# A change to a kernel

A Trainium2 kernel in raw Bass. Each change is traced through the code before it is run; then its result is given, and at the end why.

## The inputs

From the reference program:

~~~python
D_MODEL = 1024
BATCH = 1
SEQ = 256
DEPTH = 1
MLA_HEADS = 8
MLA_Q_RANK = 384
MLA_KV_RANK = 256
MLA_NOPE_DIM = 128
MLA_ROPE_DIM = 64
MLA_V_DIM = D_MODEL // MLA_HEADS
ROPE_THETA = 10000.0
Q_BLOCK = 128
DIL_GROUPS = ((128, 1), (512, 4), (2048, 16))
DIL_HEADS = 8
DIL_HEAD_DIM = D_MODEL // DIL_HEADS
N_DIL_HEADS = len(DIL_GROUPS) * DIL_HEADS
REL_BUCKETS = 32
REL_MAX_DIST = 1024
N_EXPERTS = 16
EC_CAPACITY_FACTOR = 2
D_FF_EXPERT = 2 * D_MODEL
N_BRANCHES = 2
NORM_EPS = 1e-6
NEG_INF = -1e30
COLS_DIL = len(DIL_GROUPS) * 3 * DIL_HEADS * DIL_HEAD_DIM
SPLIT_SIZES = (MLA_Q_RANK, MLA_KV_RANK, MLA_ROPE_DIM, COLS_DIL, N_BRANCHES * D_MODEL)
D_IN = sum(SPLIT_SIZES)
DEPTH_2 = 2
N_MIXERS = 2
N_SSD_LAYERS = (DEPTH_2 + N_MIXERS - 1) // N_MIXERS
N_LRU_LAYERS = DEPTH_2 // N_MIXERS
SSD_EXPAND = 2
SSD_D_INNER = SSD_EXPAND * D_MODEL
SSD_HEADDIM = 64
SSD_HEADS = SSD_D_INNER // SSD_HEADDIM
SSD_GROUPS = 4
SSD_HPG = SSD_HEADS // SSD_GROUPS
SSD_D_STATE = 128
def setup_inputs(seed=0):
    out = dict(first_inputs(seed))
    for name, value in second_inputs(seed + 1).items():
        if name != "x":
            out[name + "_2"] = value
    return out
def setup_inputs(seed=0):
    import zlib
    import numpy as np
    out = dict(_drawn_inputs(seed))
    spreads = {}
    factors = {'g_norm_mix': 6.433,
     'g_q_lat': 8.0,
     'g_kv_lat': 8.0,
     'g_norm_ffn': 3.61,
     'ssd_conv_b_2': 3.615,
     'lru_b_in_2': 2.698,
     'lru_conv_b_2': 2.911,
     'lru_b_gx_2': 26.328,
     'lru_b_ga_2': 46.653,
     'lru_b_out_2': 3.82,
     'ffn_conv_b_2': 4.27}
    for name, (base, spread) in spreads.items():
        noise = np.random.default_rng([zlib.crc32(name.encode()), seed]).standard_normal(out[name].shape)
        drawn = base * np.exp(spread * noise) if base else spread * noise
        out[name] = __import__('jax').numpy.asarray(drawn.astype(out[name].dtype))
    for name, factor in factors.items():
        out[name] = (out[name] * factor).astype(out[name].dtype)
    return out
~~~

## The kernel

This version passes the check below. Parts that the changes do not touch are left out, as marked.

~~~python
from contextlib import ExitStack
import concourse.bass as bass
from concourse import mybir
F32 = mybir.dt.float32
BF16 = mybir.dt.bfloat16
I32 = mybir.dt.int32
ALU = mybir.AluOpType
ACT = mybir.ActivationFunctionType
AX = mybir.AxisListType
P = 128
T = 256
TC = T // P
D = 1024
KD = D // P
# ... lines 15 to 24 left out
DIL_SCALE = 128.0 ** -0.5
# ... lines 26 to 34 left out
SSD_IN, SSD_H, SSD_G = 2048, 32, 4
NZ, NX = 16, 24
# ... lines 37 to 51 left out
def column_map():
    at, pieces, tile = {}, [], 0
# ... lines 54 to 66 left out
    return at, pieces, tile
COL, PIECES, N_TILES = column_map()
EARLY = len(ROW_TILES[0])
CONST = {"ident": (0, 128), "tri": (128, 128), "ones": (256, 128), "after": (384, 128),
         "rot": (512, 128), "iota": (640, 256), "freq": (896, 1), "eps": (897, 1), "token": (898, 1),
         "same_expert": (899, 16), "bucket_row": (915, 1)}
N_CONST = 916
RING_A, RING_MOE, RING_TAIL = 4, 9, 6
SLOT = 4096
MOE_SLOT = (4, 5, 1, 2, 6, 7, 8, 3, 0)
# ... lines 77 to 83 stand in the diff
    out = ["ada"] * 4 + ["mla_in"] * 2 + ["gates", "uq", "uq", "ukv"] + ["gates"] * 3
    for j in range(18):
        out.append("dil")
        if ada_after(j) is not None:
# ... lines 88 to 93 left out
class Stream:
    def __init__(self):
        self.pos, self.slots, self.need, self.frees, self.incs, self.first = {}, {}, {}, {}, {}, {}
# ... lines 97 to 134 left out
ST = Stream()
# ... lines 136 to 146 left out
def proj_done(sems, used, t):
    name, j, _, is_last = A_TILES[t]
    if is_last:
        return used, ST.pos[name][j] + 1
    return sems["pj_ps"], sum(not x[3] for x in A_TILES[:t + 1])
TILES = {"ssd_z": [4] * 4, "ssd_x": [4] * 6, "lru_in": [4] * 5, "lru_g": [NL]}
def tile_done(sems, used, sem, phases, t):
    plain = 0
    for name in phases:
        for j, n in enumerate(TILES[name]):
            if t < n:
                if t == n - 1:
                    return used, ST.first[name] + j + 1
                return sems[sem], plain + t + 1
            t -= n
            plain += n - 1
# ... lines 163 to 169 stand in the diff
             ("ssd2", 4, 512), ("ssd3", 4, 512), ("mix_post0", 8, D), ("ffn_pre0", 8, D),
             ("ffn_post0", 8, D), ("mix_pre1", 8, D), ("mix_post1", 8, D), ("ffn_pre1", 8, D),
             ("ffn_post1", 8, D)]
    out, done = {}, 0
# ... lines 174 to 178 left out
NORM = norm_list()
SEMS = ["x_loaded", "pos_loaded", "bias_in", "const_loaded", "early_loaded", "small_loaded", "router_in",
        "rows_t", "cols_ready", "x_t", "x_ready", "cond_ready", "ada_row", "ada_col", "mod_ready",
        "pos_chain", "rope_ready", "pos_done", "bias_hot", "bias_dve", "bias_fold", "near_ready", "far_t", "far_bt", "far_ps", "far_hot", "far_out", "far_ready", "sq_ready", "ss_ps",
        "std_ready", "rstd_ready", "h_ready", "h1_act", "h1_dve", "pj_ps", "pj_ev", "rot_ps", "rope_tmp", "rope_out",
        "s_ps", "s_read", "max_chain", "nmx_ready", "p_exp", "rden_ready", "p_norm", "pt_ps", "pt_ev",
        "o_ps", "o_ev", "o_read", "g_ready", "oa_gated", "mix_tmp", "mix_ready", "x1_ps", "x_new", "h2_part",
        "wr_zero", "lgt_ps", "lgt_ev", "lg_ps", "rt_chain", "nrmx_ready", "lg_exp", "aff_ready", "aft_ps",
        "h2t_ps", "h2t_ready", "diag_ready", "selb_ps", "sel_ready", "gi_in", "gi_ps", "gi_ready",
# ... lines 188 to 194 stand in the diff
        "zb_ready"]
def program(nc, A, out):
    with ExitStack() as ctx:
        def sb(name, n, dt=F32):
            return ctx.enter_context(nc.sbuf_tensor(name, [P, n], dt))
        s = {n: ctx.enter_context(nc.semaphore(n)) for n in SEMS}
        slot_in = [ctx.enter_context(nc.semaphore(f"slot_in{i}")) for i in range(RING_MOE)]
        used = ctx.enter_context(nc.semaphore("used"))
# ... lines 203 to 205 left out
        xT_ = sb("xT", KD * T)
        hT_ = sb("hT", KD * T)
        so_ = sb("so", 2 * KD * T)
# ... lines 209 to 211 left out
        zb = sb("zb", P, BF16)
        PS = ctx.enter_context(nc.psum_tensor("PS", [P, 8, 512], F32))
# ... lines 214 to 216 left out
        ident, ones, tri, after, rot = (cst(n) for n in ("ident", "ones", "tri", "after", "rot"))
        tri_ones = const[:, 128:384]
        iota, freq, eps, token, same_expert, bucket_row = (
            cst(n) for n in ("iota", "freq", "eps", "token", "same_expert", "bucket_row"))
        sq_, oa_ = so_[:, 0:KD * T], so_[:, KD * T:2 * KD * T]
        xT, hT, sq, oaT = (t.rearrange("p (k t) -> p k t", t=T) for t in (xT_[:, :], hT_[:, :], sq_, oa_))
        mixT = sq
        def slot(i, k, n, base=0):
            return arena[:, i * SLOT + base:i * SLOT + base + k * n].rearrange("p (k n) -> p k n", n=n)
        def view(tile, at, k, n):
            return tile[:, at:at + k * n].rearrange("p (k n) -> p k n", n=n)
# ... lines 228 to 233 left out
        dskip = tiny[:, 256:272]
        dtb, alog = tiny[:, 272:304], tiny[:, 304:336]
        dt_, da, dts, dtz, dtw = (view(tiny, 336 + 64 * i, 2, 32) for i in range(5))
# ... lines 237 to 281 left out
        comb = so_[:, :].rearrange("p (e t) -> p e t", t=T)
        h2tok = view(arena, MISC, 2, D)
        sel = view(arena, MISC + 2048, 2, 512)
        ye = arena[:, MISC + 3072:MISC + 4096]
        diag = arena[0:16, MISC + 4096:MISC + 4608]
        htr, sg, hd = (hT_[:, 512 * i:512 * i + 512] for i in range(3))
        xe = hT_[:, 1536:1792]
        big = arena[:, S6:S6 + 17408]
        zs, xbc = view(big, 0, NZ, T), view(big, 4096, NX, T)
# ... lines 291 to 298 stand in the diff
        fgl = [big[:, 4112 + T * i:4112 + T * i + T] for i in range(4)]
        fam = view(big, 5136, 8, T)
        xout = view(big, 8192, 2, D)
        perm = "p (l a r) -> p r a l"
# ... lines 303 to 319 left out
        ssd_w_in, ssd_w_out = krows(A["ssd_w_in_2"][0]), krows(A["ssd_w_out_2"][0])
# ... lines 321 to 330 left out
        def _(sp):
            def load(name, j, dst, src):
                if ST.frees[name][j]:
                    sp.wait_ge(used, ST.frees[name][j])
                sp.dma_start(dst, src).then_inc(slot_in[ST.slots[name][j]], 16)
            def at(name, j, k, n, base=0):
                return slot(ST.slots[name][j], k, n, base)
# ... lines 338 to 374 left out
            def expert_panel(e, j, r):
                si = MOE_SLOT[r]
                if j < 8:
                    src = (w_gate, w_up)[j // 4][:, bass.ds(e, 1), 2 * (j % 4):2 * (j % 4) + 2, :].rearrange("p o k n -> p (o k) n")
                    dst = slot(si, 2, 2048)
                else:
                    src = w_down[:, bass.ds(4 * e + j - 8, 1), :, :].rearrange("p o k n -> p (o k) n")
                    dst = slot(si, 4, D)
                sp.dma_start(dst, src).then_inc(slot_in[si], 16)
# ... lines 384 to 393 left out
            for q in range(1, RING_MOE):
                phys = MOE_SLOT[q]
                if phys < RING_A:
                    sp.wait_ge(used, ST.moe_frees[q])
                elif phys == 5:
# ... lines 399 to 403 left out
            with sp.Fori(0, 5) as i:
                for v in range(36):
                    sp.wait_ge(used, 36 * i + p0 + v + 1)
                    expert_panel(3 * i + (9 + v) // 12, (9 + v) % 12, v % RING_MOE)
# ... lines 408 to 418 stand in the diff
                up, down = krows(A["ffn_w_up_2"][layer]), krows(A["ffn_w_down_2"][layer])
                q0 = ST.first[name]
                def part(i, j):
                    b, kind = 2 * i + j // 3, j % 3
                    if kind < 2:
                        sp.dma_start(slot(TAIL_SLOT[j], 8, 512), up[:, :, bass.ds(512 * b + kind * D_FF, 512)]
                                     ).then_inc(slot_in[TAIL_SLOT[j]], 16)
                    else:
                        sp.dma_start(slot(TAIL_SLOT[j], 4, D), down[:, bass.ds(4 * b - 4, 4), :]).then_inc(slot_in[TAIL_SLOT[j]], 16)
                for j in (0, 1, 3, 4, 5):
                    if ST.frees[name][j]:
                        sp.wait_ge(used, ST.frees[name][j])
                    part(0, j)
                with sp.Fori(1, 4) as i:
                    for j in range(6):
                        sp.wait_ge(used, q0 + 6 * i + j - 5)
                        part(i, j)
                sp.wait_ge(used, q0 + 19)
                sp.dma_start(slot(TAIL_SLOT[0], 4, D), down[:, 28:32, :]).then_inc(slot_in[TAIL_SLOT[0]], 16)
# ... lines 438 to 442 left out
            sp.dma_start(slot(g, NL, P, NL * P), lru_ga).then_inc(slot_in[g], 16)
# ... lines 444 to 450 left out
            sp.wait_ge(s["out_stored"], 16 * TC)
        @block.gpsimd
        def _(pool):
            pool.memset(zb[:, :], 0.0).then_inc(s["zb_ready"], 1)
            pool.memset(wr[:, :, N_EXP:32], 0.0).then_inc(s["wr_zero"], 1)
            pool.wait_ge(s["x_new"], 16)
            pool.memset(pads[:, :, 0:3], 0.0).then_inc(s["pads_zero"], 1)
# ... lines 458 to 465 left out
        def _(act):
# ... lines 467 to 476 left out
            def cols_copy(b, tiles):
                for t in tiles:
                    n = used_rows(t)
                    ins = act.activation(cols[:, P * t:P * t + n], PS[:, b, P * (t % 4):P * (t % 4) + n], ACT.Copy)
# ... lines 481 to 488 left out
            def squares(name, src, ready, dst=sq, bias_col=None):
                for p in range((NORM[name][1] + 1) // 2):
                    if ready:
                        sem, v = ready(p)
                        act.wait_ge(s[sem], v)
                    n = min(2, NORM[name][1] - 2 * p)
                    if bias_col is None:
                        ins = act.activation(dst[:, 2 * p:2 * p + n, :], src(p, n), ACT.Square)
                    else:
                        for u in range(n):
                            c = bias_col + 2 * p + u
                            ins = act.activation(dst[:, 2 * p + u, :], src(p, n)[:, u, :], ACT.Square,
                                                 bias=cols[:, c:c + 1])
                    ins.then_inc(s["sq_ready"], 1)
            def root(name):
                i, _, width, _ = NORM[name]
                act.wait_ge(s["ss_ps"], i + 1)
                if i:
                    act.wait_ge(s["rstd_ready"], i)
                act.activation(stdt[:, :], PS[:, norm_bank(name), 0:T], ACT.Sqrt, bias=eps,
                               scale=1.0 / width).then_inc(s["std_ready"], 1)
            def norm_act(name, src, ready, first=(), bias_col=None):
                for sem, v in first:
                    act.wait_ge(s[sem], v)
                act.wait_ge(s["ss_ps"], NORM[name][0])
                squares(name, src, ready, sq, bias_col)
                root(name)
# ... lines 516 to 570 left out
            def exps(a):
# ... lines 572 to 575 left out
                for c in range(TC):
                    src = PS[:, 2 * (a % 2), T * c:T * c + T] if a < 8 else prob[a % 2][:, c, :]
# ... lines 578 to 630 left out
            for k in range(KD):
                act.wait_ge(s["h2_part"], k // 2 + 1)
                act.activation(hT[:, k, :], hT[:, k, :], ACT.Identity, bias=mod[:, 24 + k:25 + k],
                               scale=A2[:, k:k + 1]).then_inc(s["h_ready"], 1)
            act.activation(tiny[:, 119:120], eps, ACT.Exp)
            act.wait_ge(s["lgt_ps"], 1)
            act.activation(lgT, PS[:, 0, 0:T], ACT.Copy).then_inc(s["lgt_ev"], 1)
            def token_copy(b):
                act.wait_ge(s["h2t_ps"], b + 1)
                act.activation(h2tok[:, b // 2, :].rearrange("p (k m) -> p m k", k=KD)[:, 64 * (b % 2):64 * (b % 2) + 64, :],
                               PS[:, 4 + b, :].rearrange("p (m k) -> p m k", k=KD),
                               ACT.Copy).then_inc(s["h2t_ready"], 1)
# ... lines 643 to 650 left out
            def expert_act(e):
                act.wait_ge(s["xg_ps"], e + 1)
                act.activation(xe, PS[:, 0, 0:T], ACT.Copy).then_inc(s["xe_ev"], 1)
                act.wait_ge(used, p0 + 12 * e + 4)
                act.wait_ge(s["hd_done"], e + 1)
                act.activation(sg, PS[:, 1, :], ACT.Silu).then_inc(s["sg_done"], 1)
                act.wait_ge(s["ht_ps"], e + 1)
                act.activation(htr, PS[:, 3, :], ACT.Copy).then_inc(s["ht_ev"], 1)
                act.wait_ge(used, p0 + 12 * e + 12)
                act.activation(ye[:, 0:512], PS[:, 4, :], ACT.Copy).then_inc(s["ye_a"], 1)
            expert_act(0)
            with act.Fori(1, N_EXP) as e:
                expert_act(e)
# ... lines 664 to 695 stand in the diff
                up0, pz = 32 * layer, 1 + 4 + (5 * layer)
                act.wait_ge(s["pads_zero"], pz)
                with act.Fori(0, 4) as i:
                    for u in range(8):
# ... lines 700 to 703 left out
                        else:
                            act.wait_ge(used, q0 + 6 * i + 3 * fb + 2)
                        act.wait_ge(s["conv_done"], n + 1)
                        act.activation(fpad[nt][:, :, 2:2 + T],
                                       PS[:, nt, :].rearrange("p (a b) -> p a b", a=2),
                                       ACT.Copy).then_inc(s["up_ev"], 1)
# ... lines 710 to 714 left out
            act.activation(lam_b, lam_b, ACT.Exp, scale=-1.0).then_inc(s["lam_act"], 1)
# ... lines 716 to 719 left out
            for t in range(NL):
                act.wait_ge(*tile_done(s, used, "ly_ps", ["lru_in"], t))
# ... lines 722 to 724 left out
            for t in range(NL, 2 * NL):
                act.wait_ge(*tile_done(s, used, "ly_ps", ["lru_in"], t))
# ... lines 727 to 731 left out
            for h in range(NL):
                act.wait_ge(*tile_done(s, used, "lg_gate_ps", ["lru_g"], h))
# ... lines 734 to 756 left out
        def _(pe):
            def arrived(name, j):
                pe.wait_ge(slot_in[ST.slots[name][j]], ST.need[name][j])
            def tile(dst, pairs, last_sem=None, inc=1, norm=None):
                dsts = dst if isinstance(dst, list) else [dst]
                n = len(pairs) // len(dsts)
                for i, (l, r) in enumerate(pairs):
                    if norm:
                        pe.wait_ge(s["h_ready"], NORM[norm][3] + i + 1)
                    mm = pe.matmul(dsts[i // n], l, r, start=(i % n == 0), stop=(i % n == n - 1))
                if last_sem is not None:
                    mm.then_inc(last_sem, inc)
                return mm
# ... lines 770 to 777 left out
            def norm_pe(name):
                pe.wait_ge(s["std_ready"], NORM[name][0])
                square_sum(name, sq)
# ... lines 781 to 999 left out
            for q in range(4):
                a0 = 8 + 2 * q
                for i in range(9):
# ... lines 1003 to 1017 left out
                    if p % 2:
                        j = ada_after(p // 2)
                        if j is not None:
                            ada_rows(j)
                        if p // 2 == 4:
                            ada_turn(1)
# ... lines 1024 to 1039 stand in the diff
                for (name, j), chunks, moving, waits in parts:
                    arrived(name, j)
                    w = slot(ST.slots[name][j], 4, D)
                    for k in range(chunks):
                        for sem, v in waits(k):
                            pe.wait_ge(sem, v)
                        for n in range(KD):
                            mm = pe.matmul(PS[:, 4 + n // 2, T * (n % 2):T * (n % 2) + T], w[:, k, P * n:P * n + P],
                                           moving(k), start=False, stop=False, skip_group_check=True)
                    mm.then_inc(used, ST.incs[name][j])
                close_rows()
            def out_mm(k, n):
                w = slot(ST.slots["out"][k // 4], 4, D)
                return pe.matmul(PS[:, 4 + n // 2, T * (n % 2):T * (n % 2) + T], w[:, k % 4, P * n:P * n + P],
                                 mixT[:, k, :], start=False, stop=False, skip_group_check=True)
# ... lines 1055 to 1059 left out
            for k in range(6):
# ... lines 1061 to 1065 left out
                if k == 3:
                    mm.then_inc(used, ST.incs["out"][0])
# ... lines 1068 to 1070 left out
            for b in range(4):
# ... lines 1072 to 1074 left out
                if b == 3:
                    mm.then_inc(used, ST.incs["out"][1])
                close_bank(b).then_inc(s["x1_ps"], 1)
# ... lines 1078 to 1080 left out
            hr = NORM["ffn1"][3]
            pe.wait_ge(s["router_in"], 16)
            pe.wait_ge(s["wr_zero"], 1)
            for k in range(KD):
                pe.wait_ge(s["h_ready"], hr + k + 1)
                g = k % 4
                mm = pe.matmul(PS[32 * g:32 * g + 32, 0, 0:T], wr[:, k, :], hT[:, k, :], start=(k < 4), stop=(k >= 4),
                               skip_group_check=True)
# ... lines 1089 to 1115 left out
            def expert(e, v0, rounds, first):
# ... lines 1117 to 1142 left out
                for pi in range(4):
# ... lines 1144 to 1150 left out
                    mm.then_inc(used, 1)
# ... lines 1152 to 1168 left out
            norm_pe("final")
            norm_pe("mix_pre0")
            def panel_tiles(name, j, todo, ps_sem, norm=None):
                arrived(name, j)
                for n, (dst, pairs, waits) in enumerate(todo):
                    for sem, v in waits:
                        pe.wait_ge(sem, v)
                    if n < len(todo) - 1:
# ... lines 1177 to 1249 stand in the diff
                pe.wait_ge(s["std_ready"], NORM[norm][0] + 1)
                for b in range(4):
                    pe.matmul(PS[:, 4 + b, :], zb[0:1, 0:P], zb[0:1, 0:1].broadcast_to([1, 512]), start=True, stop=False,
                              skip_group_check=True)
                def up_block(i, fb, more):
                    for half in range(2):
                        j = 3 * fb + half
                        pe.wait_ge(slot_in[TAIL_SLOT[j]], ST.need[name][j] + 16 * i)
                        for n in range(4):
# ... lines 1259 to 1261 left out
                            for k in range(KD):
                                if not more and n == half == 0:
                                    pe.wait_ge(s["h_ready"], hr + k + 1)
# ... lines 1265 to 1269 left out
                        mm.then_inc(used, ST.incs[name][1] if not more and half else 1)
                def down_block(i, fb, j, loads):
# ... lines 1272 to 1278 left out
                    mm.then_inc(used, 1)
# ... lines 1280 to 1298 left out
                panel_tiles("lru_in", j, [
                    (PS[:, n, 0:T], [(w[:, k, P * n:P * n + P], hT[:, k, :]) for k in range(KD)],
                     [(s["ly_ready"], 4 * j + n - 3)] if j else []) for n in range(4)], s["ly_ps"],
                    None if j else "mix_pre1")
# ... lines 1303 to 1330 left out
        def _(dve):
# ... lines 1332 to 1336 left out
            def ts(o, i, a, b, f, g=None):
                if g is None:
                    return dve.tensor_scalar(o, i, a, None, f)
                return dve.tensor_scalar(o, i, a, b, f, g)
            def stt(o, i, a, j, f, g, **kw):
                return dve.scalar_tensor_tensor(out=o, in0=i, scalar=a, in1=j, op0=f, op1=g, **kw)
            def tt(o, a, b, f):
                return dve.tensor_tensor(o, a, b, f)
# ... lines 1345 to 1398 left out
            def bias_add(n, part=None):
# ... lines 1400 to 1406 left out
                at = 0
                for g in range(2):
                    for h in heads:
# ... lines 1410 to 1412 left out
                        if n % N_BUCKETS:
                            ins = stt(o, hot, value, o, ALU.mult, ALU.add)
                        elif g == 0:
                            ins = stt(o, hot, value, dmask[:, :, 0:T], ALU.mult, ALU.add)
                        else:
                            ins = ts(o, hot, value, None, ALU.mult)
# ... lines 1419 to 1421 left out
            def bias_fold(h0):
                dve.wait_ge(s["bias_dve"], N_BUCKETS * (h0 // 4 + 1))
                dve.wait_ge(s["far_ready"], 1)
                for h in range(h0, h0 + 4):
                    for c in range(TC):
                        third = far[:, c, h, :].rearrange("p (o j) -> p o j", o=1).broadcast_to([P, 8, 16])
                        ins = tt(bias[h][:, c, T + P:512].rearrange("p (b j) -> p b j", j=16),
                                 dmask[:, c, T + P:512].rearrange("p (b j) -> p b j", j=16), third, ALU.add)
                link("bias_fold", ins)
                for h in range(h0, h0 + 4):
                    ins = tt(bias[h][:, :, T + 64:T + P], bias[h][:, :, T:T + 64], dmask[:, :, T + 64:T + P], ALU.add)
                link("bias_fold", ins)
                for h in range(h0, h0 + 4):
                    ins = tt(bias[h][:, :, T:T + 64], bias[h][:, :, T:T + 64], dmask[:, :, T:T + 64], ALU.add)
# ... lines 1436 to 1440 left out
            def modulation(g):
                dve.wait_ge(s["ada_col"], g + 1)
                src = PS[:, 7, :].rearrange("p (n q r) -> p q n r", n=4, r=32)[:, :, :, 0]
                b0 = COL["b_ada"] + 16 * g
# ... lines 1445 to 1461 left out
            def norm_dve(name, src, dst, gain, wait=()):
                i, chunks, width, base = NORM[name]
                dve.wait_ge(s["h_ready"], base)
                for sem, v in wait:
                    dve.wait_ge(s[sem], v)
                rms(name)
                for k in range(chunks):
                    stt(dst(k), src(k), gain(k), rstd[:, :], ALU.mult, ALU.mult).then_inc(s["h_ready"], 1)
# ... lines 1470 to 1491 left out
            def max_part(a):
# ... lines 1493 to 1501 left out
                for c in range(TC):
                    ins = stt(p[:, c, :], PS[:, 2 * (a % 2) + c, :], DIL_SCALE, bias[a - 8][:, c, :], ALU.mult, ALU.add)
# ... lines 1504 to 1507 left out
            def norm_part(a):
# ... lines 1509 to 1512 left out
                for c in range(TC):
                    ins = ts(prob[a % 2][:, c, 0:w], prob[a % 2][:, c, 0:w], rden[:, a % 2, c:c + 1], None, ALU.mult)
# ... lines 1515 to 1575 left out
            for c in range(TC):
                ins = ts(aff[:, c, :], lg[:, c, :], rrec[:, c:c + 1], None, ALU.mult)
# ... lines 1578 to 1619 left out
            def gain_of(name, off=0):
                return lambda k: cols[:, COL[name] + off + k:COL[name] + off + k + 1]
            i, chunks, width, base = NORM["final"]
# ... lines 1623 to 1643 left out
            def log1p_series(z, y, w, sem):
                link(sem, ts(z, y, 2.0, None, ALU.add))
                link(sem, dve.reciprocal(z, z))
                link(sem, tt(z, z, y, ALU.mult))
                link(sem, tt(y, z, z, ALU.mult))
                link(sem, ts(w, y, 1.0 / 17, 1.0 / 15, ALU.mult, ALU.add))
                for n in (13, 11, 9, 7, 5, 3, 1):
                    link(sem, tt(w, w, y, ALU.mult))
                    link(sem, ts(w, w, 1.0 / n, None, ALU.add))
                link(sem, tt(w, w, z, ALU.mult))
                link(sem, ts(w, w, 2.0, None, ALU.mult))
            dc = "dt_chain"
            dve.wait_ge(used, ST.first["ssd_dt"] + 1)
            for c in range(TC):
                link(dc, tt(dts[:, c, :], PS[:, 4, 32 * c:32 * c + 32], dtb, ALU.add))
            stt(dtz, dts, -1.0, dts, ALU.mult, ALU.min).then_inc(s["dt_ready"], 1)
            dve.wait_ge(s["dt_act"], 2)
            log1p_series(dt_, dtz, dtw, dc)
            link(dc, ts(dts, dts, 0.0, None, ALU.max))
# ... lines 1663 to 1717 stand in the diff
                        ts(hT[:, k, :], src, bias(k), gain(k), ALU.add, ALU.mult).then_inc(s["m_ev"], 1)
                rms(name)
                dve.wait_ge(s["m_ev"], 8 * (rows_done - 1))
                both = rstd[:, :].rearrange("p (o t) -> p o t", o=1).broadcast_to([P, 2, T])
                for p in range(4):
                    tt(hT[:, 2 * p:2 * p + 2, :], hT[:, 2 * p:2 * p + 2, :], both, ALU.mult).then_inc(s["h_ready"], 2)
                    dve.wait_ge(s["h_ready"], base + 2 * p + 2)
                    tt(xT[:, 2 * p:2 * p + 2, :], xT[:, 2 * p:2 * p + 2, :], hT[:, 2 * p:2 * p + 2, :],
                       ALU.add).then_inc(s["x_new"], 2)
            def ffn_dve(name, layer):
# ... lines 1728 to 1731 left out
                with dve.Fori(0, 4) as i:
                    for u in range(9):
                        if u < 8:
# ... lines 1735 to 1738 left out
                            for half in range(2):
                                def col(base, ft=ft, half=half):
                                    return cols[:, bass.ds(ft + base + 32 * half, 1)]
                                o, src = fcv[nt][:, half, :], fpad[nt][:, half, :]
# ... lines 1743 to 1861 left out
~~~

## The check

Each version is built for the chip and then run in the instruction-level simulator with its race detector on. The run must end, and the outputs must be finite and agree with the reference within bounds. A version can fail by a data race, a semaphore race, a deadlock, NaN or inf, wrong values, a read of memory that it has not written, or a refusal by the build. The simulator fills memory that was never written with NaN and refuses most reads of bytes that still belong to an earlier tile. The race detector takes semaphore waits and drains, with what follows from them, as order. Queue order serves between TensorE's matmuls and transposes, except in the row-tile case below; on another engine it does not order a compute instruction's write after an earlier compute instruction's read, whatever the distance. It also counts as data races, when nothing orders them, two engines on one PSUM bank and 32-partition quadrant, reads included; two matmuls from different row tiles of one tiling mode into one bank and quadrant; and two Pool instructions in which different Q7 cores both read or both write the same 16 partitions, the cores being counted from each operand's start partition. A wait on an engine's compute instruction covers its earlier compute instructions. Most reads of SBUF or PSUM bytes last written under another tensor's name are refused, padding included.

## Change 1, to the kernel above

~~~diff
--- before.py
+++ after.py
@@ -77,7 +77,7 @@
 TAIL_SLOT = (2, 3, 0, 4, 5, 1)
 N_MISC = 8688
 N_PANELS = 12 * N_EXP
-TAIL = [("ssd_z", 4), ("ssd_dt", 1), ("ssd_x", 6), ("ssd_out", 4), ("ffn0", 25), ("lru_in", 5),
+TAIL = [("ssd_dt", 1), ("ssd_x", 6), ("ssd_z", 4), ("ssd_out", 4), ("ffn0", 25), ("lru_in", 5),
         ("lru_g", 1), ("lru_out", 3), ("ffn1", 25)]
 LOOPED = ("ffn0", "ffn1")
 def early_stream():
@@ -163,7 +163,9 @@
     raise AssertionError(phases)
 PIECE0 = {}
 def norm_bank(name):
-    return 3 if "post" in name or name in ("lat_q", "ffn1") else 7
+    if name == "ssd3":
+        return 4
+    return 3 if "post" in name and name != "mix_post0" or name in ("lat_q", "ffn1", "ssd0", "ssd1", "ssd2") else 7
 def norm_list():
     order = [("mix1", 8, D), ("lat_q", 3, Q_RANK), ("lat_kv", 2, KV_RANK), ("ffn1", 8, D),
              ("final", 8, D), ("mix_pre0", 8, D), ("ssd0", 4, 512), ("ssd1", 4, 512),
@@ -188,7 +190,8 @@
         "comb_ready", "xg_ps", "xe_ev", "sg_done", "hd_done", "ht_ps", "ht_ev", "ye_a", "ye_b", "y_ps", "y_acc",
         "row_ps", "z_ps", "z_ready", "xc_ev",
         "cv_chain", "cv_done", "xbc_ready", "dt_chain", "dt_act", "dt_ready", "xst_ps", "xdt_ready",
-        "cb_ps", "cb_ready", "td_ready", "d_ps", "e_ready", "m_ready", "yh_ps", "yg_tmp", "yg_ready",
+        "cb_ps", "cb_ready", "da_ready", "cs_ps", "cs_ready", "d_ps", "d_ready", "e_ready", "m_ready", "yh_ps", "yg_tmp",
+        "zs_ready", "yg_ready",
         "m_ev", "up_ps", "up_ev", "conv_tmp", "conv_g", "conv_done", "gelu_done", "am_ready", "ly_ps",
         "ly_ready", "lcv_chain", "lcv_done", "lg_gate_ps", "lsig", "lam_chain", "lam_act", "lam_ready",
         "la_act", "lb_chain", "lb_sqrt", "lh_ready", "out_ps", "out_ev", "out_stored", "pads_zero",
@@ -291,8 +294,9 @@
         xdt = view(big, 10240, 2, SSD_IN)
         cb = view(big, 14336, SSD_G, 384)
         pads = view(big, 15872, 4, 259)
-        td = [sq_[:, 384 * i:384 * i + 384] for i in range(4)]
-        em = [oa_[:, 384 * i:384 * i + 384] for i in range(3)]
+        em = [view(so_, 1024 + 768 * i, 2, 384) for i in range(3)]
+        csT, da2 = so_[0:64, 3328:3584], view(so_, 3584, 2, 64)
+        cs = view(so_, 3712, 2, SSD_H)
         yb, xb, gx, ga, la, lt = (view(big, 2560 * i, NL, T) for i in range(6))
         fpad = [view(big, 516 * i, 2, 258) for i in range(4)]
         fcv = [view(big, 2064 + 512 * i, 2, T) for i in range(4)]
@@ -408,11 +412,11 @@
             for q in range(N_PANELS - 3, N_PANELS):
                 sp.wait_ge(used, p0 + q - RING_MOE + 1)
                 expert_panel(q // 12, q % 12, q % RING_MOE)
-            for j in range(4):
-                load("ssd_z", j, at("ssd_z", j, 8, 512), ssd_w_in[:, :, 512 * j:512 * j + 512])
             load("ssd_dt", 0, at("ssd_dt", 0, 8, 32), ssd_w_in[:, :, 5120:5152])
             for j in range(6):
                 load("ssd_x", j, at("ssd_x", j, 8, 512), ssd_w_in[:, :, 512 * j + 2048:512 * j + 2560])
+            for j in range(4):
+                load("ssd_z", j, at("ssd_z", j, 8, 512), ssd_w_in[:, :, 512 * j:512 * j + 512])
             for j in range(4):
                 load("ssd_out", j, at("ssd_out", j, 4, D), ssd_w_out[:, 4 * j:4 * j + 4, :])
             def ffn_stream(name, layer):
@@ -664,32 +668,48 @@
             norm_act("final", x_piece, lambda p: ("y_acc", 8 * (N_EXP - 1) + 2 * p + 2))
             norm_act("mix_pre0", x_piece, x_at(16))
             act.wait_ge(s["pads_zero"], 1)
-            for t in range(NZ):
-                act.wait_ge(*tile_done(s, used, "z_ps", ["ssd_z"], t))
-                act.activation(zs[:, t, :], PS[:, t % 4, 0:T], ACT.Silu).then_inc(s["z_ready"], 1)
             act.wait_ge(s["dt_ready"], 1)
             act.activation(dtz, dtz, ACT.Exp).then_inc(s["dt_act"], 1)
             act.activation(alog, alog, ACT.Exp).then_inc(s["dt_act"], 1)
+            def conv_silu(t):
+                act.wait_ge(s["cv_done"], t + 1)
+                act.activation(xbc[:, t, :], xbc[:, t, :], ACT.Silu).then_inc(s["xbc_ready"], 1)
             for t in range(NX):
-                act.wait_ge(*tile_done(s, used, "z_ps", ["ssd_z", "ssd_x"], NZ + t))
+                act.wait_ge(*tile_done(s, used, "z_ps", ["ssd_x"], t))
                 if t >= 4:
                     act.wait_ge(s["cv_done"], t - 3)
-                act.activation(pads[:, t % 4, 3:3 + T], PS[:, t % 4, 0:T], ACT.Copy).then_inc(s["xc_ev"], 1)
+                act.activation(pads[:, t % 4, 3:3 + T], PS[:, t % 3, 0:T], ACT.Copy).then_inc(s["xc_ev"], 1)
                 if t >= 1:
-                    act.wait_ge(s["cv_done"], t)
-                    act.activation(xbc[:, t - 1, :], xbc[:, t - 1, :], ACT.Silu).then_inc(s["xbc_ready"], 1)
-            act.wait_ge(s["cv_done"], NX)
-            act.activation(xbc[:, NX - 1, :], xbc[:, NX - 1, :], ACT.Silu).then_inc(s["xbc_ready"], 1)
-            for h in range(SSD_H):
-                act.wait_ge(s["d_ps"], h + 1)
-                if h >= 3:
-                    act.wait_ge(s["yh_ps"], h - 2)
-                act.activation(em[h % 3], PS[:, 4 + h % 3, 0:384], ACT.Exp).then_inc(s["e_ready"], 1)
-            for g in range(SSD_G):
-                norm_act(f"ssd{g}", lambda p, n, g=g: zs[:, 4 * g + 2 * p:4 * g + 2 * p + 2, :],
-                         lambda p, g=g: ("yg_ready", 4 * g + 2 * p + 2))
+                    conv_silu(t - 1)
+            conv_silu(NX - 1)
+            def z_copy(t):
+                act.wait_ge(*tile_done(s, used, "z_ps", ["ssd_x", "ssd_z"], NX + t))
+                act.activation(zs[:, t, :], PS[:, t % 3, 0:T], ACT.Copy).then_inc(s["z_ready"], 1)
+            def group_squares(g):
+                act.wait_ge(s["ss_ps"], NORM[f"ssd{g}"][0])
+                squares(f"ssd{g}", lambda p, n: zs[:, 4 * g + 2 * p:4 * g + 2 * p + 2, :],
+                        lambda p: ("yg_ready", 4 * g + 2 * p + 2))
+            z_copy(0)
+            for i in range(NZ):
+                act.wait_ge(s["d_ready"], i + 1)
+                act.activation(em[i % 3], em[i % 3], ACT.Exp).then_inc(s["e_ready"], 1)
+                if i % 4 == 3 and i >= 7:
+                    group_squares(i // 4 - 1)
+                if i + 1 < NZ:
+                    z_copy(i + 1)
+                if i % 4 == 2:
+                    g = i // 4
+                    act.wait_ge(s["z_ready"], 4 * g + 4)
+                    act.activation(zs[:, 4 * g:4 * g + 4, :], zs[:, 4 * g:4 * g + 4, :], ACT.Silu
+                                   ).then_inc(s["zs_ready"], 1)
+                if i % 4 == 0 and i >= 8:
+                    root(f"ssd{i // 4 - 2}")
+            root("ssd2")
+            group_squares(3)
+            root("ssd3")
             def post_act(name, bias_col=None, rows_done=0):
-                norm_act(name, lambda p, n: PS[:, 4 + p, :].rearrange("p (a b) -> p a b", a=2), None,
+                b0 = 0 if name == "mix_post0" else 4
+                norm_act(name, lambda p, n: PS[:, b0 + p, :].rearrange("p (a b) -> p a b", a=2), None,
                          [("row_ps", rows_done - 1)], bias_col)
             def ffn_act(name, layer):
                 q0 = ST.first[name]
@@ -1024,16 +1044,16 @@
                         if p // 2 == 9:
                             ada_turn(2)
             dil_turn(15)
-            def open_rows():
+            def open_rows(b0=4):
+                for b in range(b0, b0 + 4):
+                    pe.matmul(PS[:, b, :], zb[0:1, 0:P], zb[0:1, 0:1].broadcast_to([1, 512]), start=True, stop=False,
+                              skip_group_check=True)
+            def close_bank(b, b0=4):
+                return pe.matmul(PS[:, b0 + b, :], zb[0:1, 0:P], zb[0:1, 0:1].broadcast_to([1, 512]), start=False,
+                                 stop=True, skip_group_check=True)
+            def close_rows(b0=4):
                 for b in range(4):
-                    pe.matmul(PS[:, 4 + b, :], zb[0:1, 0:P], zb[0:1, 0:1].broadcast_to([1, 512]), start=True, stop=False,
-                              skip_group_check=True)
-            def close_bank(b):
-                return pe.matmul(PS[:, 4 + b, :], zb[0:1, 0:P], zb[0:1, 0:1].broadcast_to([1, 512]), start=False,
-                                 stop=True, skip_group_check=True)
-            def close_rows():
-                for b in range(4):
-                    mm = close_bank(b)
+                    mm = close_bank(b, b0)
                 mm.then_inc(s["row_ps"], 1)
             def row_product(parts, n_row):
                 open_rows()
@@ -1177,73 +1197,110 @@
                         tile(dst, pairs, ps_sem, norm=norm if n == 0 else None)
                     else:
                         tile(dst, pairs, used, ST.incs[name][j])
-            for j in range(4):
-                w = slot(ST.slots["ssd_z"][j], 8, 512)
-                panel_tiles("ssd_z", j, [
-                    (PS[:, n, 0:T], [(w[:, k, P * n:P * n + P], hT[:, k, :]) for k in range(KD)],
-                     [(s["z_ready"], 4 * j + n - 3)] if j else []) for n in range(4)], s["z_ps"],
-                    None if j else "mix_pre0")
             w = slot(ST.slots["ssd_dt"][0], 8, 32)
             arrived("ssd_dt", 0)
             for c in range(TC):
-                mm = tile(PS[:, 4, 32 * c:32 * c + 32], [(hT[:, k, P * c:P * c + P], w[:, k, :]) for k in range(KD)])
+                mm = tile(PS[:, 4, 32 * c:32 * c + 32], [(hT[:, k, P * c:P * c + P], w[:, k, :]) for k in range(KD)],
+                          norm=None if c else "mix_pre0")
             mm.then_inc(used, ST.incs["ssd_dt"][0])
+            def ssd_tile(t):
+                name, j = ("ssd_x", t // 4) if t < NX else ("ssd_z", (t - NX) // 4)
+                if t % 4 == 0:
+                    arrived(name, j)
+                if 3 <= t < NX + 3:
+                    pe.wait_ge(s["xc_ev"], t - 2)
+                elif t >= NX + 3:
+                    pe.wait_ge(s["z_ready"], t - 2 - NX)
+                w = slot(ST.slots[name][j], 8, 512)
+                mm = tile(PS[:, t % 3, 0:T], [(w[:, k, P * (t % 4):P * (t % 4) + P], hT[:, k, :]) for k in range(KD)])
+                if t % 4 == 3:
+                    mm.then_inc(used, ST.incs[name][j])
+                else:
+                    mm.then_inc(s["z_ps"], 1)
+            def x_turn(q):
+                for c in range(TC):
+                    b = 2 * q + c
+                    pe.wait_ge(s["xbc_ready"], 4 * q + 4)
+                    if b >= 2:
+                        pe.wait_ge(s["xdt_ready"], b - 1)
+                    for u in range(4):
+                        mm = pe.transpose(PS[:, 5 + c, P * u:P * u + P], xbc[:, 4 * q + u, P * c:P * c + P], ident)
+                    mm.then_inc(s["xst_ps"], 1)
             for j in range(6):
-                w = slot(ST.slots["ssd_x"][j], 8, 512)
-                panel_tiles("ssd_x", j, [
-                    (PS[:, n, 0:T], [(w[:, k, P * n:P * n + P], hT[:, k, :]) for k in range(KD)],
-                     [(s["xc_ev"], 4 * j + n - 3)] if j else [(s["z_ready"], 13 + n)]) for n in range(4)], s["z_ps"])
-            pe.wait_ge(s["xc_ev"], NX)
-            for b in range(8):
-                c, q = b // 4, b % 4
-                pe.wait_ge(s["xbc_ready"], 4 * q + 4)
-                if b >= 4:
-                    pe.wait_ge(s["xdt_ready"], b - 3)
-                for u in range(4):
-                    mm = pe.transpose(PS[:, b % 4, P * u:P * u + P], xbc[:, 4 * q + u, P * c:P * c + P], ident)
-                mm.then_inc(s["xst_ps"], 1)
+                for n in range(4):
+                    ssd_tile(4 * j + n)
+                if 1 <= j <= 4:
+                    x_turn(j - 1)
+                if j == 3:
+                    pe.wait_ge(s["da_ready"], 1)
+                    pe.matmul(PS[0:64, 7, 0:T], da2[:, 0, :], tri_ones, start=True, stop=False, skip_group_check=True)
+                    pe.matmul(PS[0:64, 7, P:T], da2[:, 1, :], tri, start=False, stop=True, skip_group_check=True)
+                    pe.matmul(PS[:, 7, 256:288], tri, da[:, 0, :], start=True, stop=True)
+                    pe.matmul(PS[:, 7, 288:320], tri, da[:, 1, :], start=True, stop=False)
+                    pe.matmul(PS[:, 7, 288:320], ones, da[:, 0, :], start=False, stop=True).then_inc(s["cs_ps"], 1)
+            ssd_tile(NX)
             pe.wait_ge(s["xbc_ready"], NX)
+            pe.wait_ge(s["xdt_ready"], 8)
+            pe.wait_ge(s["cs_ready"], 2)
             for g in range(SSD_G):
-                pe.wait_ge(s["xdt_ready"], 5 + g)
                 B_, C_ = xbc[:, 16 + g, :], xbc[:, 20 + g, :]
-                pe.matmul(PS[:, g, 0:T], B_[:, 0:P], C_, start=True, stop=True)
-                pe.matmul(PS[:, g, T:384], B_[:, P:T], C_[:, P:T], start=True, stop=True).then_inc(s["cb_ps"], 1)
-            def decay(h):
-                pe.wait_ge(s["td_ready"], 2 * h + 2)
-                if h >= 3:
-                    pe.wait_ge(s["e_ready"], h - 2)
-                b = 4 + h % 3
-                t_ = td[h % 4]
-                pe.matmul(PS[:, b, 0:T], after, t_[:, 0:T], start=True, stop=False, skip_group_check=True)
-                pe.matmul(PS[:, b, P:T], ones, t_[:, T:384], start=False, stop=True, skip_group_check=True)
-                pe.matmul(PS[:, b, T:384], after, t_[:, T:384], start=True, stop=True,
-                          skip_group_check=True).then_inc(s["d_ps"], 1)
-            def head_out(h):
-                pe.wait_ge(s["m_ready"], h + 1)
-                tt = h // 2
-                if h == 0:
+                pe.matmul(PS[:, 4 + g, 0:T], B_[:, 0:P], C_, start=True, stop=True)
+                pe.matmul(PS[:, 4 + g, T:384], B_[:, P:T], C_[:, P:T], start=True, stop=True).then_inc(s["cb_ps"], 1)
+            def decay(p):
+                if p == 0:
+                    pe.wait_ge(s["cb_ready"], 4)
+                if p:
+                    pe.wait_ge(s["d_ready"], p)
+                for u in range(2):
+                    h, r = 2 * p + u, slice(32 * u, 32 * u + 32)
+                    mm = pe.matmul(PS[:, 4 + u, 0:T],
+                                   ident[r, 32 * u + h:32 * u + h + 1].broadcast_to([32, P]), csT[r, :],
+                                   start=True, stop=True)
+                    mm.then_inc(s["d_ps"], 1)
+            def head_out(p):
+                pe.wait_ge(s["m_ready"], p + 1)
+                if p == 0:
                     pe.wait_ge(s["cb_ready"], 2 * SSD_G)
-                if tt >= 4 and h % 2 == 0:
-                    pe.wait_ge(s["yg_tmp"], tt - 3)
-                r = slice(64 * (h % 2), 64 * (h % 2) + 64)
-                m = em[h % 3]
-                pe.matmul(PS[r, tt % 4, 0:T], xdt[:, 0, 64 * h:64 * h + 64], m[:, 0:T], start=True, stop=False,
-                          skip_group_check=True)
-                pe.matmul(PS[r, tt % 4, P:T], xdt[:, 1, 64 * h:64 * h + 64], m[:, T:384], start=False, stop=True,
-                          skip_group_check=True).then_inc(s["yh_ps"], 1)
-            pe.wait_ge(s["dt_ready"], 1)
-            for h in range(SSD_H + 2):
-                if h < SSD_H:
-                    decay(h)
-                if h >= 2:
-                    head_out(h - 2)
-            for g in range(SSD_G):
-                norm_pe(f"ssd{g}")
-            pe.wait_ge(s["std_ready"], NORM["ssd3"][0] + 1)
-            pe.wait_ge(s["e_ready"], SSD_H)
+                if p >= 2:
+                    pe.wait_ge(s["yg_tmp"], p - 1)
+                m, b = em[p % 3], 6 + p % 2
+                for u in range(2):
+                    h = 2 * p + u
+                    pe.matmul(PS[64 * u:64 * u + 64, b, 0:T], xdt[:, 0, 64 * h:64 * h + 64], m[:, u, 0:T],
+                              start=True, stop=False, skip_group_check=True)
+                for u in range(2):
+                    h = 2 * p + u
+                    mm = pe.matmul(PS[64 * u:64 * u + 64, b, P:T], xdt[:, 1, 64 * h:64 * h + 64],
+                                   m[:, u, T:384], start=False, stop=True, skip_group_check=True)
+                mm.then_inc(s["yh_ps"], 1)
+            for i in range(NZ):
+                decay(i)
+                if i + 1 < NZ:
+                    ssd_tile(NX + i + 1)
+                if i >= 2:
+                    head_out(i - 2)
+                if i % 4 == 3 and i >= 7:
+                    norm_pe(f"ssd{i // 4 - 1}")
+            pe.wait_ge(s["z_ready"], NZ)
+            pe.wait_ge(s["std_ready"], NORM["ssd2"][0] + 1)
+            open_rows(0)
             hr = NORM["ssd0"][3]
-            row_product([(("ssd_out", j), 4, (lambda k, j=j: zs[:, 4 * j + k, :]),
-                          (lambda k, j=j: [(s["h_ready"], hr + 4 * j + k + 1)])) for j in range(4)], 1)
+            for k in range(NZ):
+                j = k // 4
+                if k % 4 == 0:
+                    arrived("ssd_out", j)
+                w = slot(ST.slots["ssd_out"][j], 4, D)
+                pe.wait_ge(s["h_ready"], hr + k + 1)
+                for n in range(KD):
+                    mm = pe.matmul(PS[:, n // 2, T * (n % 2):T * (n % 2) + T], w[:, k % 4, P * n:P * n + P],
+                                   zs[:, k, :], start=False, stop=False, skip_group_check=True)
+                if k % 4 == 3:
+                    mm.then_inc(used, ST.incs["ssd_out"][j])
+                if k < 2:
+                    head_out(14 + k)
+                if k == 6:
+                    norm_pe("ssd3")
+            close_rows(0)
             def ffn_pe(name, layer, norm):
                 q0 = ST.first[name]
                 hr = NORM[norm][3]
@@ -1663,55 +1720,80 @@
             link(dc, tt(dt_, dts, dtw, ALU.add))
             for c in range(TC):
                 link(dc, stt(da[:, c, :], dt_[:, c, :], -1.0, alog, ALU.mult, ALU.mult))
+            for c in range(TC):
+                ins = dve.tensor_copy(da2[:, c, :].rearrange("p (r h) -> p r h", r=2),
+                                      da[:, c:c + 1, :].broadcast_to([P, 2, SSD_H]))
+            ins.then_inc(s["da_ready"], 1)
+            def x_dt(q):
+                for c in range(TC):
+                    dve.wait_ge(s["xst_ps"], 2 * q + c + 1)
+                    tt(xdt[:, c, 512 * q:512 * q + 512].rearrange("p (h n) -> p h n", n=64),
+                       PS[:, 5 + c, :].rearrange("p (h n) -> p h n", n=64),
+                       dt_[:, c, 8 * q:8 * q + 8].rearrange("p (h o) -> p h o", o=1).broadcast_to([P, 8, 64]),
+                       ALU.mult).then_inc(s["xdt_ready"], 1)
             for t in range(NX):
                 dve.wait_ge(s["xc_ev"], t + 1)
                 conv4(t, pads[:, t % 4, :], xbc[:, t, :], "ssd_conv_w_2", NX, "ssd_conv_b_2", t,
                       "cv_chain").then_inc(s["cv_done"], 1)
-            for b in range(8):
-                c, q = b // 4, b % 4
-                dve.wait_ge(s["xst_ps"], b + 1)
-                tt(xdt[:, c, 512 * q:512 * q + 512].rearrange("p (h n) -> p h n", n=64),
-                   PS[:, b % 4, :].rearrange("p (h n) -> p h n", n=64),
-                   dt_[:, c, 8 * q:8 * q + 8].rearrange("p (h o) -> p h o", o=1).broadcast_to([P, 8, 64]),
-                   ALU.mult).then_inc(s["xdt_ready"], 1)
-            for g in range(SSD_G):
+                if t >= 7 and t % 4 == 3 and t < 20:
+                    x_dt(t // 4 - 1)
+                if t == 18:
+                    dve.wait_ge(s["cs_ps"], 1)
+                    dve.tensor_copy(csT, PS[0:64, 7, 0:T]).then_inc(s["cs_ready"], 1)
+                    dve.tensor_copy(cs, PS[:, 7, 256:320].rearrange("p (c h) -> p c h", c=TC)
+                                    ).then_inc(s["cs_ready"], 1)
+            def mask_cb(g):
                 dve.wait_ge(s["cb_ps"], g + 1)
-                tt(cb[:, g, 0:T], PS[:, g, 0:T], tri_ones, ALU.mult).then_inc(s["cb_ready"], 1)
-                tt(cb[:, g, T:384], PS[:, g, T:384], tri, ALU.mult).then_inc(s["cb_ready"], 1)
-            dve.wait_ge(s["cb_ready"], 2 * SSD_G)
-            def td_part(h):
-                if h >= 4:
-                    dve.wait_ge(s["d_ps"], h - 3)
-                ts(td[h % 4][:, 0:T], tri_ones, da[:, 0, h:h + 1], None, ALU.mult).then_inc(s["td_ready"], 1)
-                ts(td[h % 4][:, T:384], tri, da[:, 1, h:h + 1], None, ALU.mult).then_inc(s["td_ready"], 1)
-            def m_part(h):
-                dve.wait_ge(s["e_ready"], h + 1)
-                tt(em[h % 3], em[h % 3], cb[:, h // 8, :], ALU.mult).then_inc(s["m_ready"], 1)
+                tt(cb[:, g, 0:T], PS[:, 4 + g, 0:T], tri_ones, ALU.mult).then_inc(s["cb_ready"], 1)
+                tt(cb[:, g, T:384], PS[:, 4 + g, T:384], tri, ALU.mult).then_inc(s["cb_ready"], 1)
+            def span(p):
+                if p >= 3:
+                    dve.wait_ge(s["yh_ps"], p - 2)
+                if p == 0:
+                    dve.wait_ge(s["cs_ready"], 2)
+                for u in range(2):
+                    h = 2 * p + u
+                    dve.wait_ge(s["d_ps"], h + 1)
+                    ts(em[p % 3][:, u, 0:T], PS[:, 4 + u, 0:T], cs[:, 0, h:h + 1], 0.0, ALU.subtract, ALU.min)
+                    ins = ts(em[p % 3][:, u, T:384], PS[:, 4 + u, P:T], cs[:, 1, h:h + 1], 0.0,
+                             ALU.subtract, ALU.min)
+                ins.then_inc(s["d_ready"], 1)
+            def weigh(p):
+                dve.wait_ge(s["e_ready"], p + 1)
+                if p == 0:
+                    dve.wait_ge(s["cb_ready"], 2 * SSD_G)
+                g = p // 4
+                tt(em[p % 3], em[p % 3], cb[:, g:g + 1, :].broadcast_to([P, 2, 384]), ALU.mult
+                   ).then_inc(s["m_ready"], 1)
             def y_part(t):
-                dve.wait_ge(s["yh_ps"], 2 * t + 2)
-                stt(xbc[:, t, :], xbc[:, t, :], dskip[:, t:t + 1], PS[:, t % 4, 0:T], ALU.mult,
+                dve.wait_ge(s["yh_ps"], t + 1)
+                stt(xbc[:, t, :], xbc[:, t, :], dskip[:, t:t + 1], PS[:, 6 + t % 2, 0:T], ALU.mult,
                     ALU.add).then_inc(s["yg_tmp"], 1)
                 dve.wait_ge(s["yg_tmp"], t + 1)
+                dve.wait_ge(s["zs_ready"], t // 4 + 1)
                 tt(zs[:, t, :], zs[:, t, :], xbc[:, t, :], ALU.mult).then_inc(s["yg_ready"], 1)
-            td_part(0)
-            td_part(1)
-            for h in range(SSD_H + 4):
-                if h + 2 < SSD_H:
-                    td_part(h + 2)
-                if 1 <= h <= SSD_H:
-                    m_part(h - 1)
-                if h >= 4 and h % 2 == 1:
-                    y_part((h - 4) // 2)
+            def group_norm(g):
+                norm_dve(f"ssd{g}", lambda k: zs[:, 4 * g + k, :], lambda k: zs[:, 4 * g + k, :],
+                         gain_of("ssd_norm_2", 4 * g), [("yg_ready", 4 * g + 4)])
             for g in range(SSD_G):
-                norm_dve(f"ssd{g}", lambda k, g=g: zs[:, 4 * g + k, :], lambda k, g=g: zs[:, 4 * g + k, :],
-                         gain_of("ssd_norm_2", 4 * g), [("yg_ready", 16)])
+                mask_cb(g)
+            for i in range(NZ + 3):
+                if i < NZ:
+                    span(i)
+                if 1 <= i <= NZ:
+                    weigh(i - 1)
+                if i >= 3:
+                    y_part(i - 3)
+                if i % 4 == 1 and i >= 9:
+                    group_norm(i // 4 - 2)
+            group_norm(3)
             def post_dve(name, gain, rows_done, bias=None):
-                base = NORM[name][3]
+                base, b0 = NORM[name][3], 0 if name == "mix_post0" else 4
                 dve.wait_ge(s["h_ready"], base)
                 for k in range(KD):
                     if k % 2 == 0:
                         dve.wait_ge(s["sq_ready"], PIECE0[name] + k // 2 + 1)
-                    src = PS[:, 4 + k // 2, T * (k % 2):T * (k % 2) + T]
+                    src = PS[:, b0 + k // 2, T * (k % 2):T * (k % 2) + T]
                     if bias is None:
                         ts(hT[:, k, :], src, gain(k), None, ALU.mult).then_inc(s["m_ev"], 1)
                     else:
~~~

### Trace

1. The hunks, in order.
- `TAIL` and the SP loads: order becomes ssd_dt, ssd_x, ssd_z.
- `norm_bank`: ssd0..2 on bank 3, ssd3 on bank 4, mix_post0 on bank 7.
- `SEMS`: `td_ready` goes; `da_ready`, `cs_ps`, `cs_ready`, `d_ready`, `zs_ready` arrive.
- Views in `so_`: `em` at 1024..3328, `csT` 3328..3584, `da2` 3584..3712, `cs` 3712..3776.
- ACT: x and z tiles in banks `t % 3`; Exp in place on `em`; interleaved Silu, squares and roots.
- `open_rows`/`close_rows` take `b0`.
- PE: transposes to banks 5, 6; cumulative sums to bank 7; cb to 4..7; `decay` to 4, 5; `head_out` to 6, 7; output rows to 0..3.
- DVE: `da2` copy, `x_dt`, `csT`/`cs` copies, `span`, `weigh`, `y_part`, `group_norm`; `post_dve` with `b0`.

2. Overlap in `so_`. `sq` is 0..2048 and `em[0]` is 1024..1792, `em[1]` 1792..2560. The ssd norms have 4 chunks, so their squares fill 0..1024 only. mix_post0 fills all of `sq`, after `row_ps` and `ss_ps`, which follow the last `head_out`. The views end at 3776 of 4096, all under the name `so`.

3. Tile banks. `ssd_tile(3)` reuses bank 0 after `xc_ev` 1. t=24 waits `xc_ev` 22 (tile 21, bank 0); t=26 waits 24 (tile 23, bank 2). t=27 waits `z_ready` 1 (tile 24, bank 0); t=39 waits 13 (tile 36). `tile_done` over ["ssd_x","ssd_z"] counts three plain `z_ps` increments per panel, as PE emits them.

4. `x_turn`/`x_dt`. b=2 reuses bank 5 after `xdt_ready` 1. `x_dt(0)` follows conv 7 and needs `x_turn(0)`, issued after tile 7, needing `xbc_ready` 4, given at ACT t=4 after `cv_done` 4. `x_turn(3)` follows tile 19 and needs `xbc_ready` 16 (ACT t=16); `x_dt(3)` follows conv 19. DVE at t=18 needs `cs_ps`, issued at j=3. No cycle forms.

5. Bank 7, cumulative sums. The group on partitions 0:64, columns 0:256, finishes before the `start=True` at 256:288, so clearing bits costs it no data. The second matmul adds on 128:256 where the first set bits. Columns 288:320 get start, then accumulate. The only reader is DVE, after `cs_ps`; the cb overwrite waits `cs_ready` 2. The prior reader, root of mix_pre0, precedes `h_ready`. Bank 4's dt read precedes `xdt_ready` 8 on DVE.

6. `decay` operands and values. `ident[r, 32*u+h]` with h up to 31 gives column 63 at most, inside rows 32:64. Both operands start at partition 32u. `csT[32u+h, t]` is the running sum over 256 tokens; `span` subtracts `cs` per partition and clamps with min 0, so Exp stays at most 1, and `cb` masks by `tri`. This equals the old sum over positions after s up to t. Whether the builder takes a free-dim broadcast as stationary operand, the Trainium skill does not say.

7. Row tiles. u=0 is row tile 0 into bank 4, u=1 row tile 32 into bank 5: different banks. Bank 4 always gets row tile 0. `close_rows(0)` uses partition 0 only, on banks 0..3.

8. Does `decay(0)` collide with `mask_cb`? It waits `cb_ready` 4, which covers g=0, 1 (banks 4, 5). `head_out(0)` waits 8 for banks 6, 7. `decay(p)` waits `d_ready` p, attached to the last `ts` of `span(p-1)`, covering both banks. Within `span`, DVE reads bank 4 after `d_ps` h+1 while PE writes bank 5.

9. `em` rotation. `span(3)` rewrites `em[0]` after `yh_ps` 1, which follows `m_ready` 1 and `e_ready` 1. `span(15)` waits 13 (`head_out(12)`, `em[0]`). `head_out(p)` waits `yg_tmp` p-1, releasing bank 6+p%2 from `y_part(p-2)`. The two u groups use different quadrants, so their start flags are independent.

10. Main-loop progress. PE trip i: `decay(i)` needs `span(i-1)`; `head_out(i-2)` needs `weigh(i-2)` (DVE trip i-1) and `y_part(i-4)` (DVE trip i-1). DVE trip i: `span(i)` needs `head_out(i-3)` (PE trip i-1); `y_part(i-3)` the same. `y_part(0)` at trip 3 needs `zs_ready` 1: ACT trip 2, after `z_copy(3)`, tile 27, PE trip 2. `y_part(12)` at trip 15 needs ACT trip 14. Consistent.

11. Group norms. `group_squares(0)` at ACT trip 7 needs `yg_ready` 4 (DVE trip 6); `norm_pe` ssd0 at PE trip 7; root at ACT trip 8; `group_norm(0)` at DVE trip 9. Group 1: trips 11, 11, 12, 13. Group 2: squares at ACT 15 need `y_part(11)`, trip 14; PE 15; root after the loop; `group_norm(2)` at DVE 17. `root(ssd1)` at trip 12 needs `rstd_ready` from trip 9. Bank 3 rewrites wait `std_ready`. `group_norm` writes `zs` that ACT squared; root follows squares on ACT, and `rms` (left out) takes the `std_ready` result.

12. Tail on PE. `open_rows(0)` waits `z_ready` 16 and ssd2's `std_ready`, freeing banks 0..3. k=0 needs `h_ready` hr+1 (trip 9), then `head_out(14)`: `m_ready` 15 (DVE 15), `yg_tmp` 13 (DVE 15). `head_out(15)`: `m_ready` 16 and `yg_tmp` 14, DVE 16. DVE 17: `y_part(14)`, then `group_norm(2)`; DVE 18: `y_part(15)`. At k=6 `norm_pe("ssd3")` needs squares after `yg_ready` 16, which needs only the above. k≤6 needs hr+7 (trip 13). It writes bank 4, last read by `span(15)`, covered through `m_ready` 16. k=12 needs `group_norm(3)`, after root ssd3. No cycle.

13. mix_post0 sum on bank 7: last reader `y_part(15)` precedes `yg_ready` 16, hence ssd3. The following `ffn_pe` opens banks 4..7 after its own norm's `std_ready`. ACT squares and DVE reads of bank b0+p are separated by `sq_ready`. Its up tiles write banks 0..3 after `h_ready` of ffn_pre0, past `post_dve`.

14. Slot stream. `used` increments keep the TAIL order: dt, x0..5, z0..3 (tiles 27, 31, 35, 39), out0..3. Loads wait only on earlier panels; `ST` itself is left out.

15. Same-engine hazards. The `da2` copy follows `link(dc, …)`, whose body is left out; the chain above uses it between dependent ops. ACT Silu on `zs` waits `z_ready`. `span(0)` waits `cs_ready` 2 for its scalar. `da2`, `csT`, `cs` lie in the `oa_` half; its last earlier users (`comb`) precede the final norm, hence `used`. The in-place dtz Exp still waits `dt_ready` 1; the removed PE wait on it is replaced by step 5's order.

16. Weighing. No certain fault appeared. The riskiest new access is `decay(0)` writing banks 4, 5 while DVE still masks 6, 7, closed by `pe.wait_ge(s["cb_ready"], 4)`; next is bank 4 for ssd3, closed by `m_ready` 16. Open points are the broadcast stationary operand and rounding in the difference of cumulative sums. The forecast is a pass.

Verdict before the run: it passes the check (chance of passing: 69 in 100).

### Result

The version passed the check. It also gave the right result on a Trainium2 chip.

## Why change 1 passed

A near version failed with a data race:

~~~text
PsumBankConflict: PSUM bank conflict (core 0): DVE READ(PS) and the earlier PE WRITE(PS) both use PSUM bank 4, partitions 0-31, and nothing orders them: the earlier instruction is PE instruction #3643 and engine DVE is only synchronized with PE instructions through #3633.
Prior Instruction I-4615 :  PE Matmult out=[dt.float32@PS_set+2304:[[4096, 128], [1, 256]]] in=[dt.float32@so_set+3328:[[4096, 32], [1, 256]], dt.float32@const_set+2:[[916, 32], [0, 128]]] start_tensor_calc=True stop_tensor_calc=True tile_size=(32, 128) tile_position=(0, 0)  update:S[d_ps]++1
[cut]
~~~

From that version to this one (the hunks that bear on the fault; 4 others are left out):

~~~diff
--- before.py
+++ after.py
@@ -1248,9 +1250,9 @@
                 if p == 0:
                     pe.wait_ge(s["cb_ready"], 4)
-                if p >= 2:
-                    pe.wait_ge(s["d_ready"], p - 1)
+                if p:
+                    pe.wait_ge(s["d_ready"], p)
                 for u in range(2):
                     h, r = 2 * p + u, slice(32 * u, 32 * u + 32)
-                    mm = pe.matmul(PS[:, 4 + u, T * (p % 2):T * (p % 2) + T],
+                    mm = pe.matmul(PS[:, 4 + u, 0:T],
                                    ident[r, 32 * u + h:32 * u + h + 1].broadcast_to([32, P]), csT[r, :],
                                    start=True, stop=True)
@@ -1750,8 +1753,8 @@
                     dve.wait_ge(s["cs_ready"], 2)
                 for u in range(2):
-                    h, at = 2 * p + u, T * (p % 2)
+                    h = 2 * p + u
                     dve.wait_ge(s["d_ps"], h + 1)
-                    ts(em[p % 3][:, u, 0:T], PS[:, 4 + u, at:at + T], cs[:, 0, h:h + 1], 0.0, ALU.subtract, ALU.min)
-                    ins = ts(em[p % 3][:, u, T:384], PS[:, 4 + u, at + P:at + T], cs[:, 1, h:h + 1], 0.0,
+                    ts(em[p % 3][:, u, 0:T], PS[:, 4 + u, 0:T], cs[:, 0, h:h + 1], 0.0, ALU.subtract, ALU.min)
+                    ins = ts(em[p % 3][:, u, T:384], PS[:, 4 + u, P:T], cs[:, 1, h:h + 1], 0.0,
                              ALU.subtract, ALU.min)
                 ins.then_inc(s["d_ready"], 1)
~~~

The weak place is the reuse of PSUM banks 4 and 5 between `decay` on PE and `span` on DVE. Each `decay(p)` writes `PS[:, 4 + u, 0:T]` on all 128 partitions, and `span(p - 1)` reads the same banks. The line `pe.wait_ge(s["d_ready"], p)` holds the write back until the last `ts` of `span(p - 1)` is done. A wait on an engine's compute instruction covers its earlier compute instructions, so all four reads are covered.

The near version alternated column halves, `T * (p % 2)`, and waited only for `d_ready` `p - 1`. `decay(1)` therefore had no wait on `span(0)`. The message's write has `so_set+3328`, which is `csT`, and `const_set+2`, so u=0, h=2, p=1. Its output is at `PS_set+2304` = 4·512 + 256, bank 4, second half. The DVE read is likely the first `ts` of `span(0)`, which waited only for `d_ps` 1.

The rule comes from the check, the message and the Trainium skill page "PSUM — Partial Sum Buffer". Two engines on one bank and quadrant collide even at disjoint columns. In this version `head_out` alternates whole banks, `6 + p % 2`, and from p=2 on waits for `yg_tmp` `p - 1`; how the near version placed it is not printed.

The trace in hindsight. Step 8 decided it: `decay(p)` waits `d_ready` p, which covers both banks. Step 16 ranked `decay(0)` as the riskiest access instead, but the near version broke on the reuse at p=1.

Step 12's "k≤6 needs hr+7 (trip 13)" holds as an upper bound: `group_norm(1)` comes at DVE trip 13 and gives hr+5..hr+8, while k=0..3 need only hr+1..hr+4 from trip 9. No step of the trace is contradicted by the printed code.

Steps 11, 14 and 15 rested on left-out `rms`, `ST` and `link`. The result settles both open doubts of step 16. The builder took the broadcast `ident` operand, and the difference of cumulative sums stayed within bounds, on the chip as well.

To carry over. When a PE-to-DVE pipeline is moved onto fewer PSUM banks, check that each matmul waits for the last read of that bank by the other engine. Two column halves of one bank, on the same partitions, are not a double buffer.
